# A change to a kernel

A Trainium2 kernel in raw Bass. Each change is traced through the code before it is run; then its result is given, and at the end why.

## The inputs

From the reference program:

~~~python
D_MODEL = 2048
BATCH = 1
SEQ = 256
DEPTH = 1
HEAD_DIM = 128
N_ATTN_HEADS = 8
ATTN_WIDTH = N_ATTN_HEADS * HEAD_DIM
N_CONV_GROUPS = 8
CONV_CH = N_CONV_GROUPS * HEAD_DIM
MIX_WIDTH = ATTN_WIDTH + CONV_CH
IN_COLS = 3 * ATTN_WIDTH + 2 * CONV_CH
CONV_K = 31
MOBA_BLOCK = 256
MOBA_TOPK = 3
Q_CHUNK = 128
D_FF = -(-8 * D_MODEL // (3 * 256)) * 256
N_MOD = 6
RMS_EPS = 1e-6
LN_EPS = 1e-5
NEG_INF = -1e30
CTX_LEN = 256
GRID_W = 64
N_MIXERS = 3
MIXER_NA = 0
MIXER_GMLP = 1
MIXER_CONV = 2
NA_HEADS = 16
HEAD_DIM_2 = D_MODEL // NA_HEADS
WIN_H = 8
WIN_W = 16
QROWS = 2
GM_WIDTH = 2 * D_MODEL
GM_GROUPS = 16
GM_GROUP_DIM = GM_WIDTH // GM_GROUPS
GM_CHUNK = 128
FFN_DIM = 5504
EPS = 1e-6
_drawn_inputs = setup_inputs
def setup_inputs(seed=0):
    out = dict(first_inputs(seed))
    for name, value in second_inputs(seed + 1).items():
        if name != "x":
            out[name + "_2"] = value
    return out
def setup_inputs(seed=0):
    import zlib
    import numpy as np
    out = dict(_drawn_inputs(seed))
    spreads = {}
    factors = {'mix_pre_g': 8.0,
     'mix_post_g': 8.0,
     'conv_b': 5.942,
     'conv_ln_g': 8.0,
     'conv_ln_b': 8.0,
     'ffn_pre_g': 7.252,
     'ffn_post_g': 8.0,
     'norm_mix_g_2': 8.0,
     'b_ada_2': 3.362,
     'na_q_g_2': 8.0,
     'na_k_g_2': 8.0,
     'na_rpb_2': 8.0,
     'ffn_conv_b_2': 42.974,
     'norm_ffn_g_2': 8.0}
    for name, (base, spread) in spreads.items():
        noise = np.random.default_rng([zlib.crc32(name.encode()), seed]).standard_normal(out[name].shape)
        drawn = base * np.exp(spread * noise) if base else spread * noise
        out[name] = __import__('jax').numpy.asarray(drawn.astype(out[name].dtype))
    for name, factor in factors.items():
        out[name] = (out[name] * factor).astype(out[name].dtype)
    return out
~~~

## The kernel

This version passes the check below. Parts that the changes do not touch are left out, as marked.

~~~python
from contextlib import ExitStack
import concourse.bass as bass
from concourse import mybir
F32 = mybir.dt.float32
F32R = mybir.dt.float32r
ALU = mybir.AluOpType
ACT = mybir.ActivationFunctionType
AX = mybir.AxisListType.X
P = 128
D = 2048
KD = D // P
SEQ = 256
NT = SEQ // P
HD = 128
C = 512
GH = C // HD
TILE = 1024
RING = 4
CT = KD * C // TILE
H1 = 8
TAPS = 31
FF1 = 5632
FF2 = 5504
NCH = FF1 // C
# ... lines 25 to 37 left out
T_OUT1 = T_QKV1 + 6 * CT
T_FF1 = T_OUT1 + 2 * KD
T_DOWN1 = T_FF1 + 2 * NCH * CT
T_QKV2 = T_DOWN1 + 2 * (FF1 // P)
T_OUT2 = T_QKV2 + 12 * CT
# ... lines 43 to 45 left out
UNITS = 2 * KD
def program(nc, ins, out):
    ctx = ExitStack()
    with ctx:
# ... lines 50 to 55 left out
        tmp = at("tmp", [P, D], 16 * KB)
# ... lines 57 to 67 left out
        acc0 = at("acc0", [P, D], 112 * KB)
        acc1 = at("acc1", [P, D], 120 * KB)
# ... lines 70 to 83 left out
        E = 176 * KB
# ... lines 85 to 105 left out
        acc_s = at("acc_s", [P, D], 160 * KB)
# ... lines 107 to 119 left out
        sums = at("sums", [P, C], E + 24 * KB)
# ... lines 121 to 123 left out
        ones = at("ones", [P, P], S0 + 512)
        vecs = at("vecs", [P, 112], S0 + 1024)
# ... lines 126 to 129 left out
        cols = at("cols", [P, 10, KD], S0 + 4064)
# ... lines 131 to 136 left out
        ps = ctx.enter_context(nc.psum_tensor("ps", [P, 8, C], F32))
# ... lines 138 to 142 left out
        def sem(name):
            return ctx.enter_context(nc.semaphore(name))
# ... lines 145 to 147 left out
        tile_used = sem("tile_used")
# ... lines 149 to 158 left out
        ada_used = sem("ada_used")
        acc_clear = sem("acc_clear")
        acc_bias = [sem(f"acc_bias{i}") for i in range(3)]
# ... lines 162 to 171 left out
        tr_done = [sem(f"tr_done{i}") for i in range(2)]
        tr_free = [sem(f"tr_free{i}") for i in range(2)]
        pair_free = [sem(f"pair_free{i}") for i in range(3)]
# ... lines 175 to 216 left out
        act_step = sem("act_step")
        M, m = {}, 0
        for name, n in (("vec", 2), ("start", 8), ("a_g1", 4), ("a_sh2", 2), ("att1a", 4), ("a_sh2b", 2),
                        ("ln", 1), ("att1", 4), ("a_sc2", 1), ("x2", 4), ("a_g2", 2),
                        ("b_sh1", 2), ("b_sc1", 2), ("lat", 4), ("ctx", 4),
                        ("qkv2", 14), ("b_sh2", 1), ("qkv2b", 10), ("att2", 4), ("b_sc2", 1), ("x7", 4),
                        ("b_g2", 2), ("end", 0)):
            M[name] = m
            m += n
        USE0 = {"a0": 0, "k1": 1, "gate1": 3, "qkv2": 3 + NCH, "gate2": 11 + NCH}
        USE1 = {"g": 0, "v1": 2, "up1": 4, "kc2": 4 + NCH, "up2": 8 + NCH}
        USE2 = {"a1": 0, "q1": 1, "ff1": 3, "qkv2": 3 + NCH}
        F_OUT1, F_DOWN1 = 0, KD
        F_OUT2 = F_DOWN1 + 2 * (FF1 // P)
        F_DOWN2 = F_OUT2 + KD
# ... lines 232 to 238 stand in the diff
        def down_parts(K):
            return K // 4, -(-K // 4) + 4
        UNITS1 = 16
        PER_GROUP = 2 * GH
# ... lines 243 to 284 left out
        def _(sp):
# ... lines 286 to 291 left out
            def tile_rows(T, j, w, row, half):
                s = j % RING
                src = w[bass.ds(row, P), half * TILE:(half + 1) * TILE]
                sp.wait_ge(lo_ready, T + j + 1)
                sp.dma_start(raw[:, s, :], src).then_inc(raw_landed[s], 16)
            def unit(w, sec, n, row, half):
# ... lines 298 to 311 stand in the diff
                tile_rows(T0, m, w, order[m % KD] * P, m // KD)
# ... lines 313 to 331 left out
                def one(i, j):
                    if j < CT:
                        tile_cols(T0 + CT + i * (2 * CT), j, w_u, j, off + i * C)
                    else:
                        tile_cols(T0 + CT + i * (2 * CT), j, w_g, j - CT, i * C + C)
                return one
            one = gate_up(T_FF1, w_gate, w_up1, 0)
            for j in range(CT):
# ... lines 340 to 365 stand in the diff
                a, b = down_parts(K)
# ... lines 367 to 377 left out
                for j in range(2 * K // RING * RING, 2 * K):
# ... lines 379 to 385 stand in the diff
                        unit(ada2, 2, (i - start) * 2 + (UNITS * 8 + before + j // 2), (i - start) * P + before // 2 * P, j // 2)
                return one_unit
# ... lines 388 to 403 stand in the diff
                        qkv2(i, j)
                    elif i < 3:
                        qkv2(i + 1, j - 3 * CT)
# ... lines 407 to 414 stand in the diff
                out_tile(T_OUT2, m, w_o2, ORDER2)
            one = gate_up(T_FF2, w_up2, w_up2, FF2)
            for j in range(CT):
# ... lines 418 to 424 stand in the diff
            TT = T_FF2 + CT + LASTP * 2 * CT
# ... lines 426 to 445 left out
        def _(pool):
# ... lines 447 to 512 left out
            pool.wait_ge(acc_clear, 1)
            pool.dma_start(acc_s[0:1, :], ins["ada_b"][0:1, 4 * D:5 * D]).then_inc(scale_bias, 16)
            for u in range(UNITS):
                src = ins["ada_w"][0][u // 2 * P:(u // 2 + 1) * P, 4 * D + u % 2 * TILE:4 * D + (u % 2 + 1) * TILE]
                if u < 4:
                    pool.wait_ge(group_done, GROUPS - 2 + u // 2)
# ... lines 519 to 524 stand in the diff
                pool.wait_ge(tile_used, T_FF1 + RING + 10 + 8 * n)
# ... lines 526 to 534 left out
            link(pool.affine_select(out=v, in_=v, compare_op=ALU.is_gt, fill=NEG, base=WH - W,
# ... lines 536 to 541 stand in the diff
                pool.wait_ge(max_ready, i * PER_GROUP + (UNITS1 + u - 1))
                for r in range(2):
# ... lines 544 to 552 stand in the diff
            def link(ins_):
# ... lines 554 to 776 left out
            def out_tile(T0, order, m):
                hi(T0, m)
                if m < KD:
                    stage_hi(o_first(m)[0], order[m])
            def out_rest(T0, order, norm, phase):
                act.activation(stat[:, 61:62], ones[:, 0:1], ACT.Sqrt)
                for m in range(BESIDE + 1 + PER_GROUP, 2 * KD):
                    out_tile(T0, order, m)
                    if m == KD + (RING if norm else 2 * RING):
                        half_stats(norm, phase)
# ... lines 787 to 846 left out
                def one(m, k):
                    hi(T0, m)
                    stage_hi(f_hi[:, m % RING, :], k)
# ... lines 850 to 870 left out
            def columns_of_u(i, bank):
                act.wait_ge(ut_done, i + 2)
                act.activation(ff[:, bass.ds(i * GH, GH), :], ps[:, bank:bank + 2, :].rearrange("p b (g n) -> p (b g) n", g=2),
                               ACT.Copy).then_inc(pair_free[2], 1)
# ... lines 875 to 1016 left out
        def _(dve):
# ... lines 1018 to 1022 left out
            def lo(T, j):
                s = j % RING
                dve.wait_ge(hi_ready, T + (j + 1))
                dve.tensor_tensor(w_lo[:, s, :], raw[:, s, :], w_hi[:, s, :].bitcast(F32), ALU.subtract).then_inc(lo_ready, 1)
            def unit(n, k, half, vec, acc, then_ctx=None):
                dve.wait_ge(ada_landed[half], n * 8 + (16 - 8 * half - 40 * UNITS))
                dve.wait_ge(ada_used, n + 1)
                a = acc[:, half * TILE:(half + 1) * TILE]
                ins_ = dve.scalar_tensor_tensor(out=a, in0=ada[:, half, :], scalar=cact[:, bass.ds(k + vec * KD, 1)],
                                                in1=a, op0=ALU.mult, op1=ALU.add)
                if then_ctx is not None:
                    a2 = then_ctx[:, half * TILE:(half + 1) * TILE]
                    ins_ = dve.scalar_tensor_tensor(out=a2, in0=ada[:, half, :], scalar=cact[:, bass.ds(k + 2 * KD, 1)],
                                                    in1=a2, op0=ALU.mult, op1=ALU.add)
                ins_.then_inc(ada_used, 1)
            def scale_unit(u):
                dve.wait_ge(scale_landed[u % 4], 16 * (u // 4 + 1))
                dve.wait_ge(ada_used, UNITS * 4 + u + 1)
                a = acc_s[:, u % 2 * TILE:(u % 2 + 1) * TILE]
                dve.scalar_tensor_tensor(out=a, in0=scale_w[u // 2 % 2][:, u % 2, :], scalar=cact[:, u // 2:u // 2 + 1], in1=a,
                                         op0=ALU.mult, op1=ALU.add).then_inc(ada_used, 1)
            def clear(acc):
                dve.memset(acc[:, :], 0.0).then_inc(acc_clear, 1)
            def shift_cols(M_, idx):
                for b in range(2):
                    dve.wait_ge(tr_done[b], M_ + 1)
                    dve.tensor_copy(cols[:, idx, 8 * b:8 * b + 8], ps[:, 6 + b, 0:8]).then_inc(tr_free[b], 1)
            def scale_cols(M_, idx, g, bank=6):
                for b in range(2):
                    dve.wait_ge(tr_done[b], M_ + 1)
                    dve.scalar_tensor_tensor(out=cols[:, idx, 8 * b:8 * b + 8], in0=ps[:, bank + b, 0:8], scalar=1.0,
                                             in1=vecs[:, g + 8 * b:g + 8 * b + 8], op0=ALU.add, op1=ALU.mult)\
                        .then_inc(tr_free[b], 1)
            def gate_rows(M_, post=None):
                for c in range(4):
                    b = c % 2
                    dve.wait_ge(tr_done[b], M_ + c // 2 + 1)
# ... lines 1060 to 1070 left out
            def make_diag(n, slot):
                r = rows_rstd(n)
                dve.tensor_scalar(diag[:, slot, :], ident[:, :], r, None, ALU.mult).then_inc(xn_ready, 1)
# ... lines 1074 to 1244 left out
            def second_scale(n):
                if n == 2:
                    dve.wait_ge(scale_bias, 16)
                if n in (2, 3, 4, 5, 7):
                    scale_unit((2, 3, 4, 5, 7).index(n))
# ... lines 1250 to 1308 left out
            def turn(n, phase, Tend, bufs, n0, m_, after=lambda: None, beside=lambda n: None):
# ... lines 1310 to 1320 left out
                r = rows_rstd(n)
# ... lines 1322 to 1331 stand in the diff
                rows(0)
# ... lines 1333 to 1345 left out
            def out_rest(T0, F0, order, norm, phase, units=lambda m: None):
                units(BESIDE + PER_GROUP)
                for m in range(BESIDE + 1 + PER_GROUP, 2 * KD):
                    out_tile(T0, F0, order, m)
                    if m == KD + RING + 1:
                        half_gated(norm, phase, out_bufs)
                    units(m)
            def out_tile(T0, F0, order, m):
                lo(T0, m)
                if m < KD:
                    stage_lo(F0 + m, o_lo[:, m, :], o_hi[:, m, :], order[m])
# ... lines 1357 to 1370 left out
            def later_sc2(m):
                if m in SC2_OUT:
                    scale_unit(SC2_LN + 2 + len(SC2_ATT) + m - SC2_OUT[0])
            softmax(PER_GROUP, M["att1"], NT, causal, None, beside_out1, tight=True)
# ... lines 1375 to 1390 stand in the diff
                dve.wait_ge(ut_done, i + 1)
                for t in range(NT):
# ... lines 1393 to 1398 stand in the diff
                    unit(i * 12 + (UNITS * 5 + u), i * 6 + u // 2, u % 2, 0, acc0)
# ... lines 1400 to 1403 left out
            gate_up_1(0, 2, u_g2)
# ... lines 1405 to 1416 stand in the diff
                    unit(i * 8 + (UNITS * 6 + u - 24), i * 4 + (u // 2 - 12), u % 2, 1, acc1, tmp)
# ... lines 1418 to 1431 stand in the diff
                if n in FIRST_ROWS:
# ... lines 1433 to 1438 left out
            def down_tile(T0, F0, m, k, i=0):
                lo(T0 + i * RING, m)
                stage_lo(F0 + m + i * RING, f_lo[:, m % RING, :], f_hi[:, m % RING, :], k)
            def down_phase(T0, F0, K, loops, norm, phase, middle=lambda m: None, after_first=lambda: None):
# ... lines 1443 to 1456 left out
                for m in range(2 * K // RING * RING, 2 * K):
# ... lines 1458 to 1469 stand in the diff
                        unit(i * 2 + (UNITS * 8 + before - 2 * start + j // 2), i + (before // 2 - start), j // 2, 1, acc1)
                return one_unit
# ... lines 1472 to 1481 stand in the diff
                    n = 6 + int(m == FF1 // P + RING + 8)
                    dve.wait_ge(std_ready, n + 1)
# ... lines 1484 to 1491 stand in the diff
                    dve.tensor_copy(acc0[:, c * C:(c + 1) * C], ps[:, c, :]).then_inc(g1_read, 1)
# ... lines 1493 to 1496 left out
            dve.wait_ge(acc_bias[1], 64)
# ... lines 1498 to 1548 left out
            for m in range(2, BESIDE):
                stage_lo(F_OUT2 + m, o_lo[:, m, :], o_hi[:, m, :], ORDER2[m])
# ... lines 1551 to 1558 stand in the diff
            dve.wait_ge(acc_bias[0], 32)
            dve.tensor_copy(stat[:, 62:63], stat[:, 63:64]).then_inc(ff_ready, 1)
            def z_sum(pair, i, groups=GH):
                dve.wait_ge(zlo_ready, 2 * i + (pair + 1))
                z = z_of[pair][:, 0:groups, :]
                dve.tensor_tensor(z, ps[:, 4 * pair:4 * pair + groups, 0:SEQ], z, ALU.add).then_inc(pair_free[pair], 1)
# ... lines 1565 to 1638 left out
        def _(pe):
            pe.sem_inc(lo_ready, RING)
            pe.sem_inc(tile_used, RING)
            pe.sem_inc(ada_used, 2 + 4 * UNITS)
            pe.sem_inc(ut_done, 1)
            for s in pair_free:
                pe.sem_inc(s, 1)
# ... lines 1646 to 1652 stand in the diff
                    if j == 0:
                        pe.wait_ge(pair_free[pair], use + 1)
                    if ready is not None and hi_ is hc_hi:
                        pe.wait_ge(hlo_ready, ready)
                    for kk in range(2):
# ... lines 1658 to 1660 left out
                        for t in ts:
# ... lines 1662 to 1682 stand in the diff
                if j == 0:
                    pe.wait_ge(pair_free[pair], use + 1)
# ... lines 1685 to 1713 left out
            def to_columns(src, m_, groups=GH):
                for b in range(2):
                    bank_free(b, m_)
                    for g in range(2 * b, min(2 * b + 2, groups)):
                        for t in range(NT):
# ... lines 1719 to 1732 stand in the diff
                    bank_free(b, m_ + c // 2)
                    pe.matmul(ps[:, 6 + b, :], ones[:, :], acc[:, c * C:(c + 1) * C], start=True, stop=True)\
                        .then_inc(tr_done[b], 1)
# ... lines 1736 to 1910 left out
            for i in range(2):
# ... lines 1912 to 1920 left out
                def qkv_written():
                    pe.wait_ge(pair_free[2], i + (USE2["q1"] + 2))
                    pe.wait_ge(pair_free[0], i + (USE0["k1"] + 2))
                    pe.wait_ge(pair_free[1], i + (USE1["v1"] + 2))
                mixer_columns(T + CT, 0, i + USE0["k1"])
                for n in range(CT):
                    if n == 4:
                        conv_mean()
                    chunk_tile(T, 2 * CT, n, [(*lat, 1, i + USE1["v1"])])
# ... lines 1930 to 1936 stand in the diff
                    a = slice(t * P, (t + 1) * P)
                    for c in range(2):
# ... lines 1939 to 1977 stand in the diff
            for g in range(H1):
                mm = pe.matmul(ps[:, 7, 0:SEQ], mean1[:, :], sq_ln[:, g * SEQ:(g + 1) * SEQ], start=(g == 0), stop=(g == H1 - 1))
            mm.then_inc(tr_done[1], 1)
            out_first(T_OUT1, F_OUT1, None, range(1, 2))
            attention(PER_GROUP, M["att1"], NT, qkv_written, lambda u: out_tile(T_OUT1, F_OUT1, BESIDE + u), tight=True)
# ... lines 1983 to 1991 stand in the diff
                for g in range(GH):
                    for t in range(NT):
# ... lines 1994 to 2029 stand in the diff
                                pe.wait_ge(pair_free[second[0]], second[1] + 1)
# ... lines 2031 to 2040 stand in the diff
                last_rows(T0 + m, lambda j: (f_hi[:, (m + j) % RING, :], f_lo[:, (m + j) % RING, :], F0 + m + j))
            def last_u():
                for b in range(2):
# ... lines 2044 to 2059 stand in the diff
                    bank_free(b, M["ctx"] + e)
                    for k in range(2):
                        kk = 4 * e + 2 * b + k
                        for t in range(NT):
                            mm = pe.transpose(ps[:, 6 + b, (k * NT + t) * P:(k * NT + t + 1) * P],
                                              ctx_n[t][:, kk * P:(kk + 1) * P], ident[:, :])
                    mm.then_inc(tr_done[b], 1)
            def b_g1_sums():
                pe.wait_ge(ada_used, 2 + 9 * UNITS)
                for c in range(4):
# ... lines 2070 to 2076 stand in the diff
                    pe.wait_ge(pair_free[2], i * 2 + (USE2["qkv2"] + 2))
                    to_columns(nat_a, Mb)
                def k_columns():
                    pe.wait_ge(pair_free[0], i * 2 + (USE0["qkv2"] + 2))
                    to_columns(nat_b, Mb + 1)
                    pe.wait_ge(pair_free[1], i + (USE1["kc2"] + 2))
                    to_columns(nat_a, Mb + 2)
                def v_written():
# ... lines 2085 to 2106 stand in the diff
                pe.wait_ge(pair_free[1], i + (USE1["up2"] + 2))
# ... lines 2108 to 2119 left out
            wide_chunk(T, CT, 0, i + USE0["gate2"] + 1, TAILC)
# ... lines 2121 to 2127 stand in the diff
        "ffn_w_up_2", "ffn_conv_w_2", "ffn_conv_b_2", "ffn_w_down_2"]
# ... lines 2129 to 2133 left out
    arrays, ins = {}, {}
# ... lines 2135 to 2137 left out
        ins[name] = nc.dram_tensor(f"in_{name}", a.shape, mybir.dt.from_np(a.dtype), kind="ExternalInput").ap()
# ... lines 2139 to 2142 left out
~~~

## The check

Each version is built for the chip and then run in the instruction-level simulator with its race detector on. The run must end, and the outputs must be finite and agree with the reference within bounds. A version can fail by a data race, a semaphore race, a deadlock, NaN or inf, wrong values, a read of memory that it has not written, or a refusal by the build. The simulator fills memory that was never written with NaN and refuses most reads of bytes that still belong to an earlier tile. The race detector takes semaphore waits and drains, with what follows from them, as order. Queue order serves between TensorE's matmuls and transposes, except in the row-tile case below; on another engine it does not order a compute instruction's write after an earlier compute instruction's read, whatever the distance. It also counts as data races, when nothing orders them, two engines on one PSUM bank and 32-partition quadrant, reads included; two matmuls from different row tiles of one tiling mode into one bank and quadrant; and two Pool instructions in which different Q7 cores both read or both write the same 16 partitions, the cores being counted from each operand's start partition. A wait on an engine's compute instruction covers its earlier compute instructions. Most reads of SBUF or PSUM bytes last written under another tensor's name are refused, padding included.

## Change 1, to the kernel above

~~~diff
--- before.py
+++ after.py
@@ -232,7 +232,7 @@
         ORDER1 = [*range(GH), *range(H1, KD), *range(GH, H1)]
         ORDER2 = list(range(KD))
         BESIDE = 3
-        G1_MIDDLE = (44, 45, 46, 47, 50, 52, 54, 56, 57, 58)
+        G1_MIDDLE = (44, 45, 46, 47, 50, 52, 53, 54, 55, 56, 57, 58)
         PH_OUT1, PH_DOWN1, PH_OUT2, PH_DOWN2 = range(4)
         ROWS_TURN = ((1, 0), (1, 1), (0, 0), (0, 1), (1, 2), (0, 2), (1, 3), (0, 3))
         ROWS_PLAIN = tuple((1 - o, e) for e in range(4) for o in range(NT))
@@ -298,14 +298,9 @@
                 src = w[bass.ds(row, P), sec * D + half * TILE:sec * D + (half + 1) * TILE]
                 sp.wait_ge(ada_used, n + 1)
                 sp.dma_start(ada[:, half, :], src).then_inc(ada_landed[half], 16)
-            def bias_row(n, which, b, sec):
-                acc = (acc0, acc1, tmp)[which]
-                sp.wait_ge(acc_clear, n)
-                sp.dma_start(acc[0:1, :], b[0:1, sec * D:(sec + 1) * D]).then_inc(acc_bias[which], 16)
             w_in, w_out1, w_gate, w_up1, w_down1 = (ins[k][0] for k in ("w_in", "w_out", "w_gate", "w_up", "w_down"))
             w_qkv, w_o2, w_up2, w_down2 = (ins[k][0] for k in ("na_w_qkv_2", "na_w_o_2", "ffn_w_up_2", "ffn_w_down_2"))
             ada1, ada2 = ins["ada_w"][0], ins["w_ada_2"][0]
-            b1, b2 = ins["ada_b"], ins["b_ada_2"]
             def ag_col(i, g):
                 return (3 + g) * H1 * HD + C * i
             def out_tile(T0, m, w, order):
@@ -340,26 +335,28 @@
                 tile_cols(T_FF1, j, w_gate, j, 0)
             for j in range(3):
                 one(0, j)
-            bias_row(2, 0, b1, 5)
+            def ff1_tile(i, n):
+                j = n + 3
+                if j < 2 * CT:
+                    one(i, j)
+                else:
+                    one(i + 1, j - 2 * CT)
             def ff1_loop(start, end, w=None, sec=0, n0=0, per=8, row0=0):
                 with sp.Fori(start, end) as i:
                     for n in range(2 * CT):
-                        j = n + 3
-                        if j < 2 * CT:
-                            one(i, j)
-                        else:
-                            one(i + 1, j - 2 * CT)
+                        ff1_tile(i, n)
                         if w is not None:
                             for u in range((n + 1) * per // 16, (n + 2) * per // 16):
                                 unit(w, sec, n0 + (i - start) * per + u, (i - start) * (per // 2 * P) + row0 + u // 2 * P, u % 2)
             ff1_loop(0, 2, ada1, 5, UNITS * 5, per=12)
             ff1_loop(2, 3, ada1, 5, UNITS * 5 + 24, row0=12 * P)
-            bias_row(3, 1, b2, 0)
-            bias_row(4, 2, b2, 0)
             ff1_loop(3, 7, ada2, 0, UNITS * 6)
-            bias_row(5, 1, b2, 1)
-            bias_row(6, 2, b2, 1)
-            ff1_loop(7, NCH - 1, ada2, 1, UNITS * 7)
+            for n in range(2 * CT):
+                ff1_tile(7, n)
+                if n in (7, 9, 11, 13):
+                    u = (n - 7) // 2
+                    unit(ada2, 1, UNITS * 7 + u, u // 2 * P, u % 2)
+            ff1_loop(8, NCH - 1, ada2, 1, UNITS * 7 + 4, row0=2 * P)
             for j in range(3, CT):
                 one(NCH - 1, j)
             def down(T0, w, K, loops, middle=lambda m: None):
@@ -379,7 +376,10 @@
                     tile_rows(T0, j, w, (j - K) * P, 1)
             def u_sc1(i, j):
                 if j % 2:
-                    unit(ada2, 1, i * 2 + (UNITS * 7 + 24 - 2 + j // 2), i * P + 11 * P, j // 2)
+                    unit(ada2, 1, i * 2 + (UNITS * 7 + 20 - 2 + j // 2), i * P + 9 * P, j // 2)
+            def u_g1_first(i, j):
+                if j >= 2:
+                    unit(ada2, 2, UNITS * 8 + j - 2, 0, j - 2)
             def u_g1(before, start):
                 def one_unit(i, j):
                     if j % 2:
@@ -388,16 +388,15 @@
             def u_g1_middle(m):
                 if m in G1_MIDDLE:
                     u = G1_MIDDLE.index(m)
-                    unit(ada2, 2, UNITS * 8 + 8 + u, (8 + u) // 2 * P, u % 2)
+                    unit(ada2, 2, UNITS * 8 + 6 + u, (6 + u) // 2 * P, u % 2)
             a, b = down_parts(FF1 // P)
             down(T_DOWN1, w_down1, FF1 // P,
-                 [(1, 5, u_sc1), (5, 6, lambda i, j: None), (6, 7, lambda i, j: bias_row(7, 1, b2, 2) if j == 3 else None),
-                  (7, a, u_g1(0, 7)), (b, 2 * (FF1 // P) // RING, u_g1(8 + len(G1_MIDDLE), b))], u_g1_middle)
+                 [(1, 7, u_sc1), (7, 8, lambda i, j: None), (8, 9, u_g1_first), (9, a, u_g1(2, 9)),
+                  (b, 2 * (FF1 // P) // RING, u_g1(6 + len(G1_MIDDLE), b))], u_g1_middle)
             def qkv2(i, j):
                 tile_cols(T_QKV2 + i * (3 * CT), j, w_qkv, j % CT, i * C + j // CT * D)
             for n in range(CT + 3):
                 qkv2(0, n)
-            bias_row(8, 1, b2, 3)
             for i in range(4):
                 for j in range(CT + 3 if i == 0 else 3, 3 * CT + 3):
                     if j < 3 * CT:
@@ -407,8 +406,6 @@
                     else:
                         out_tile(T_OUT2, j - 3 * CT, w_o2, ORDER2)
                     u = j - 3 - CT
-                    if u == 0 and i == 2:
-                        bias_row(9, 1, b2, 4)
                     if u >= 0:
                         unit(ada2, 3 + i // 2, UNITS * 9 + i * 16 + u, (i % 2 * 8 + u // 2) * P, u % 2)
             for m in range(3, 2 * KD):
@@ -418,7 +415,6 @@
                 tile_cols(T_FF2, j, w_up2, j, 0)
             for j in range(3):
                 one(0, j)
-            bias_row(10, 0, b2, 5)
             ff1_loop(0, 4, ada2, 5, UNITS * 11)
             ff1_loop(4, NCH - 2)
             LASTP = NCH - 2
@@ -519,6 +515,13 @@
                 else:
                     pool.wait_ge(ada_used, UNITS * 4 + u - 1)
                 pool.dma_start(scale_w[u // 2 % 2][:, u % 2, :], src).then_inc(scale_landed[u % 4], 16)
+            def bias_row(n, which, b, sec):
+                acc = (acc0, acc1, tmp)[which]
+                pool.wait_ge(acc_clear, n)
+                pool.dma_start(acc[0:1, :], ins[b][0:1, sec * D:(sec + 1) * D]).then_inc(acc_bias[which], 16)
+            bias_row(2, 0, "ada_b", 5)
+            bias_row(3, 1, "b_ada_2", 0)
+            bias_row(4, 2, "b_ada_2", 0)
             pool.wait_ge(x_ready, NT)
             pool.wait_ge(table_landed, 16 * (H2 + TABLE_PARTS))
             for n in range(TABLE_PARTS):
@@ -536,6 +539,10 @@
                                     pattern=[[0, H2 * DR], [-1, GRID - W]], channel_multiplier=1))
             pool.dma_start(skew_d, skew_s[:, :, :]).then_inc(table_landed, 16)
             pool.wait_ge(table_landed, 16 * TABLE_DMAS)
+            bias_row(5, 1, "b_ada_2", 1)
+            bias_row(6, 2, "b_ada_2", 1)
+            bias_row(7, 1, "b_ada_2", 2)
+            bias_row(8, 1, "b_ada_2", 3)
             pool.wait_ge(hlo_ready, 32)
             def unit_bias(i, u):
                 c = u % 2
@@ -544,9 +551,14 @@
                     src = skew_d[:, bass.ds(i * (GH * DR) + (u // 2 * DR + ROWS - 1 - 2 * c - r), ROWS), :]
                     pool.dma_start(bias_t[r * GRID:(r + 1) * GRID, c, :],
                                    src.rearrange("p a b -> p (a b)")).then_inc(bias_landed[c], 16)
-            with pool.Fori(0, 4) as i:
+            with pool.Fori(0, 2) as i:
                 for u in range(PER_GROUP):
                     unit_bias(i, u)
+            bias_row(9, 1, "b_ada_2", 4)
+            with pool.Fori(2, 4) as i:
+                for u in range(PER_GROUP):
+                    unit_bias(i, u)
+            bias_row(10, 0, "b_ada_2", 5)
         @block.scalar
         def _(act):
             steps = [0]
@@ -1322,10 +1334,10 @@
                 part(1, 0, r)
                 part(1, 1, r)
                 lo(Tend, 0)
+                make_diag(n + 1, 1)
                 dve.wait_ge(tile_used, Tend + RING)
                 dve.wait_ge(y_read, 2 * phase + 2)
                 gated(0, scr)
-                make_diag(n + 1, 1)
                 r = rows_rstd(n + 2)
                 part(0, 0, r)
                 lo(Tend, 1)
@@ -1375,16 +1387,18 @@
             out_rest(T_OUT1, F_OUT1, ORDER1, True, PH_OUT1, later_sc2)
             scale_cols(M["a_sc2"], 2, 64, 4)
             turn(2, PH_OUT1, T_FF1, out_bufs, 8, M["x2"])
+            def gate_up_1_once(i, units):
+                T = T_FF1 + CT + i * (2 * CT)
+                for n in range(CT):
+                    lo(T, n + 3)
+                    units(i, n)
+                up_act(i)
+                for n in range(CT, 2 * CT):
+                    lo(T, n + 3)
+                    units(i, n)
             def gate_up_1(start, end, units):
                 with dve.Fori(start, end) as i:
-                    T = T_FF1 + CT + i * (2 * CT)
-                    for n in range(CT):
-                        lo(T, n + 3)
-                        units(i, n)
-                    up_act(i)
-                    for n in range(CT, 2 * CT):
-                        lo(T, n + 3)
-                        units(i, n)
+                    gate_up_1_once(i, units)
             def up_act(i):
                 dve.wait_ge(tile_used, T_FF1 + 2 * CT + RING + i * (2 * CT))
                 dve.wait_ge(pair_free[0], i + (USE0["gate1"] + 2))
@@ -1393,6 +1407,8 @@
                     s = dve.tensor_tensor(u_tok[:, t, :], ps[:, 2 + t, :], sig[:, t, :], ALU.mult)
                 s.then_inc(pair_free[1], 1)
             clear(acc0)
+            clear(acc1)
+            clear(tmp)
             dve.wait_ge(acc_bias[0], 16)
             def u_g2(i, n):
                 for u in range((n + 1) * 12 // 16, (n + 2) * 12 // 16):
@@ -1405,12 +1421,8 @@
             gate_up_1(2, 3, u_g2_last)
             dve.wait_ge(post_landed, 32)
             gate_rows(M["a_g2"], post2)
-            def clear_both(n0, n1):
-                clear(acc1)
-                clear(tmp)
-                dve.wait_ge(acc_bias[1], n0)
-                dve.wait_ge(acc_bias[2], n1)
-            clear_both(16, 16)
+            for n in (1, 2):
+                dve.wait_ge(acc_bias[n], 16)
             def u_sh1(i, n):
                 if n % 2 == 0:
                     u = n // 2
@@ -1418,14 +1430,26 @@
             gate_up_1(3, 5, u_sh1)
             dve.wait_ge(table_landed, 16 * TABLE_DMAS)
             gate_up_1(5, 7, u_sh1)
-            shift_cols(M["b_sh1"], 5)
-            shift_cols(M["b_sh1"] + 1, 7)
-            clear_both(32, 32)
+            def u_sc1_first(i, n):
+                if n == 3:
+                    shift_cols(M["b_sh1"], 5)
+                    shift_cols(M["b_sh1"] + 1, 7)
+                if n == 4:
+                    clear(acc1)
+                if n == 5:
+                    clear(tmp)
+                if n == 8:
+                    dve.wait_ge(acc_bias[1], 32)
+                    dve.wait_ge(acc_bias[2], 32)
+                if n in (8, 10, 12, 14):
+                    u = (n - 8) // 2
+                    unit(UNITS * 7 + u, u // 2, u % 2, 1, acc1, tmp)
             def u_sc1(i, n):
                 if n % 2 == 0:
                     u = n // 2
-                    unit(i * 8 + (UNITS * 7 + u - 56), i * 4 + (u // 2 - 28), u % 2, 1, acc1, tmp)
-            gate_up_1(7, NCH - 1, u_sc1)
+                    unit(i * 8 + (UNITS * 7 + u - 60), i * 4 + (u // 2 - 30), u % 2, 1, acc1, tmp)
+            gate_up_1_once(7, u_sc1_first)
+            gate_up_1(8, NCH - 1, u_sc1)
             T = T_FF1 + CT + (NCH - 1) * 2 * CT
             FIRST_ROWS = (2, 3, 4)
             def first_row(n, F0):
@@ -1458,12 +1482,16 @@
                     down_tile(T0, F0, m, m - K)
             def d_sc1(i, j):
                 if j % 2:
-                    unit(i * 2 + (UNITS * 7 + 24 - 2 + j // 2), i + 11, j // 2, 1, acc1, tmp)
+                    unit(i * 2 + (UNITS * 7 + 20 - 2 + j // 2), i + 9, j // 2, 1, acc1, tmp)
             def d_sc1_cols(i, j):
-                if j == 3:
+                if j == 0:
                     scale_cols(M["b_sc1"], 4, 80)
                     scale_cols(M["b_sc1"] + 1, 6, 80)
                     clear(acc1)
+                if j == 2:
+                    dve.wait_ge(acc_bias[1], 48)
+                if j >= 2:
+                    unit(UNITS * 8 + j - 2, 0, j - 2, 1, acc1)
             def d_g1(before, start):
                 def one_unit(i, j):
                     if j % 2:
@@ -1472,10 +1500,7 @@
             def d_g1_middle(m):
                 if m in G1_MIDDLE:
                     u = G1_MIDDLE.index(m)
-                    unit(UNITS * 8 + 8 + u, (8 + u) // 2, u % 2, 1, acc1)
-            def d_bias(i, j):
-                if j == 3:
-                    dve.wait_ge(acc_bias[1], 48)
+                    unit(UNITS * 8 + 6 + u, (6 + u) // 2, u % 2, 1, acc1)
             def d_ctx(m):
                 d_g1_middle(m)
                 if m in (FF1 // P + RING + 6, FF1 // P + RING + 8):
@@ -1484,8 +1509,8 @@
                     dve.reciprocal(stat[:, 36 + n:37 + n], stat[:, 32 + n:33 + n]).then_inc(ctx_std, 1)
             a, b = down_parts(FF1 // P)
             down_phase(T_DOWN1, F_DOWN1, FF1 // P,
-                       [(1, 5, d_sc1), (5, 6, d_sc1_cols), (6, 7, d_bias), (7, a, d_g1(0, 7)),
-                        (b, 2 * (FF1 // P) // RING, d_g1(8 + len(G1_MIDDLE), b))], True, PH_DOWN1, d_ctx)
+                       [(1, 7, d_sc1), (7, 8, lambda i, j: None), (8, 9, d_sc1_cols), (9, a, d_g1(2, 9)),
+                        (b, 2 * (FF1 // P) // RING, d_g1(6 + len(G1_MIDDLE), b))], True, PH_DOWN1, d_ctx)
             def b_g1_rows():
                 for c in range(4):
                     dve.wait_ge(g1_sums, c + 1)
@@ -1551,8 +1576,10 @@
             out_tile(T_OUT2, F_OUT2, ORDER2, BESIDE)
             softmax(3 * PER_GROUP + UNITS1, M["att2"], 2 * NT, bias_t, 3 * (32 * GH),
                     lambda u: out_tile(T_OUT2, F_OUT2, ORDER2, BESIDE + 1 + u), tight=True)
-            scale_cols(M["b_sc2"], 8, 96)
-            out_rest(T_OUT2, F_OUT2, ORDER2, False, PH_OUT2)
+            def b_sc2_cols(m):
+                if m == BESIDE + PER_GROUP + 3:
+                    scale_cols(M["b_sc2"], 8, 96)
+            out_rest(T_OUT2, F_OUT2, ORDER2, False, PH_OUT2, b_sc2_cols)
             boundary(12, PH_OUT2, T_FF2, out_bufs)
             first_chunk(T_FF2, 32, M["x7"])
             clear(acc0)
@@ -1646,7 +1673,7 @@
             def bank_free(b, m_):
                 if not (isinstance(m_, int) and m_ == 0):
                     pe.wait_ge(tr_free[b], m_)
-            def chunk_tile(T, j0, j, targets, width=C, early=False, ts=range(NT), ready=None):
+            def chunk_tile(T, j0, j, targets, width=C, early=False, ts=range(NT), ready=None, between=iter(())):
                 s = (j0 + j) % RING
                 pe.wait_ge(lo_ready, T + (j0 + j + 1 + RING))
                 for (hi_, lo_, pair, use) in targets:
@@ -1662,21 +1689,25 @@
                             o = ps[:, 2 * pair + t, 0:width]
                             a = slice(t * P, (t + 1) * P)
                             pe.matmul(o, hi_[:, k, a], wh, start=(k == 0), stop=False)
+                            next(between, None)
                             pe.matmul(o, hi_[:, k, a], wl, start=False, stop=False)
+                            next(between, None)
                             mm = pe.matmul(o, lo_[:, k, a], wh, start=False, stop=(k == KD - 1))
+                            next(between, None)
                     if early:
                         mm.then_inc(early_done, 1)
                         early = False
                 if 0 in ts:
                     mm.then_inc(tile_used, 1)
-            def chunk(T, j0, targets, width=C, middle=None, last=None, rows_ready=None):
+            def chunk(T, j0, targets, width=C, middle=None, last=None, rows_ready=None, between=iter(())):
                 for j in range(CT):
                     if j == 4 and middle is not None:
                         middle()
                     if j == CT - 1 and last is not None:
                         chunk_tile(T, j0, j, last, width, True)
                     else:
-                        chunk_tile(T, j0, j, targets, width, ready=None if rows_ready is None else rows_ready + j // 2 * 2 + 2)
+                        chunk_tile(T, j0, j, targets, width, ready=None if rows_ready is None else rows_ready + j // 2 * 2 + 2,
+                                   between=between)
             def columns_tile(T, j0, j, pair, use, width=C):
                 s = (j0 + j) % RING
                 pe.wait_ge(lo_ready, T + (j0 + j + 1 + RING))
@@ -1719,14 +1750,18 @@
                             mm = pe.transpose(ps[:, 6 + b, (g % 2 * NT + t) * P:(g % 2 * NT + t + 1) * P],
                                               src[:, t, g * P:(g + 1) * P], ident[:, :])
                     mm.then_inc(tr_done[b], 1)
-            def sum_columns(acc, m_, bank=6):
-                for b in range(2):
-                    bank_free(b, m_)
-                    for k in range(8):
-                        kk = 8 * b + k
-                        mm = pe.matmul(ps[:, bank + b, k:k + 1], acc[:, kk * P:(kk + 1) * P], ones[:, 0:1],
-                                       start=True, stop=True)
-                    mm.then_inc(tr_done[b], 1)
+            def column_sums(*sums, bank=6):
+                for acc, units_, m_ in sums:
+                    pe.wait_ge(ada_used, 2 + units_)
+                    for b in range(2):
+                        bank_free(b, m_)
+                        for k in range(8):
+                            kk = 8 * b + k
+                            mm = pe.matmul(ps[:, bank + b, k:k + 1], acc[:, kk * P:(kk + 1) * P], ones[:, 0:1],
+                                           start=True, stop=True)
+                            if k == 7:
+                                mm.then_inc(tr_done[b], 1)
+                            yield
             def sum_rows(m_, acc=acc0):
                 for c in range(4):
                     b = c % 2
@@ -1930,7 +1965,7 @@
                     mixer_rest(T + 2 * CT + n)
                 if i == 0:
                     attention(0, M["att1a"], NT, qkv_written, lambda u: columns_tile(T, 3 * CT, u, 2, USE2["q1"] + 1))
-            def row_product(T, s, fh, fl, half, first, last, ts, hold=None):
+            def row_product(T, s, fh, fl, half, first, last, ts, hold=None, between=iter(())):
                 for t in ts:
                     if hold is not None:
                         pe.wait_ge(pair_free[hold[t][0]], hold[t][1] + 1)
@@ -1939,39 +1974,43 @@
                         o = ps[:, 4 * t + 2 * half + c, :]
                         wh, wl = w_hi[:, s, c * C:(c + 1) * C], w_lo[:, s, c * C:(c + 1) * C]
                         pe.matmul(o, fh[:, a], wh, start=first, stop=False)
+                        next(between, None)
                         pe.matmul(o, fh[:, a], wl, start=False, stop=False)
+                        next(between, None)
                         mm = pe.matmul(o, fl[:, a], wh, start=False, stop=last)
+                        next(between, None)
                 return mm
-            def last_rows(T, operands):
+            def last_rows(T, operands, between=iter(())):
                 for t in (1, 0):
                     for j in range(RING):
                         fh, fl, F = operands(j)
                         if t:
                             pe.wait_ge(flo_ready, F + 1)
                             pe.wait_ge(lo_ready, T + (j + 1 + RING))
-                        mm = row_product(T, (T + j) % RING, fh, fl, 1, False, j == RING - 1, (t,))
+                        mm = row_product(T, (T + j) % RING, fh, fl, 1, False, j == RING - 1, (t,),
+                                         between=between if j else iter(()))
                         if t == 0:
                             mm.then_inc(tile_used, 1)
                     if t:
                         mm.then_inc(later_done, 1)
             def out_operands(F0, m):
                 return *o_first(m % KD), F0 + m % KD
-            def out_tile(T0, F0, m, hold=None):
+            def out_tile(T0, F0, m, hold=None, between=iter(())):
                 fh, fl, F = out_operands(F0, m)
                 pe.wait_ge(flo_ready, F + 1)
                 pe.wait_ge(lo_ready, T0 + (m + 1 + RING))
-                row_product(T0, m % RING, fh, fl, m // KD, m % KD == 0, m % KD == KD - 1, range(NT), hold).then_inc(tile_used, 1)
+                row_product(T0, m % RING, fh, fl, m // KD, m % KD == 0, m % KD == KD - 1, range(NT), hold, between)\
+                    .then_inc(tile_used, 1)
             def out_first(T0, F0, hold, ms=range(BESIDE)):
                 for m in ms:
                     out_tile(T0, F0, m, hold if m == 0 else None)
-            def out_rest(T0, F0, m_, late=lambda: None):
+            def out_rest(T0, F0, m_, first=iter(()), last=iter(())):
                 for m in range(BESIDE + PER_GROUP, 2 * KD - RING):
                     if m == KD:
                         for b in range(2):
                             pe.wait_ge(tr_free[b], m_)
-                    out_tile(T0, F0, m)
-                late()
-                last_rows(T0 + 2 * KD - RING, lambda j: out_operands(F0, 2 * KD - RING + j))
+                    out_tile(T0, F0, m, between=first)
+                last_rows(T0 + 2 * KD - RING, lambda j: out_operands(F0, 2 * KD - RING + j), last)
             out_first(T_OUT1, F_OUT1, ((0, USE0["k1"] + 2), (2, USE2["q1"] + 2)), range(1))
             pe.wait_ge(sq_ready, 1)
             bank_free(1, M["ln"])
@@ -1983,9 +2022,8 @@
             def second_scale():
                 pe.wait_ge(half_read, 2)
                 pe.wait_ge(half_squares, 2)
-                pe.wait_ge(ada_used, 2 + 5 * UNITS)
-                sum_columns(acc_s, M["a_sc2"], 4)
-            out_rest(T_OUT1, F_OUT1, M["a_sc2"], second_scale)
+                yield from column_sums((acc_s, 5 * UNITS, M["a_sc2"]), bank=4)
+            out_rest(T_OUT1, F_OUT1, M["a_sc2"], last=second_scale())
             turn(T_FF1, (*lat, 0, USE0["gate1"]), M["x2"], 2, 8)
             def columns_of_u(i, bank):
                 pe.wait_ge(pair_free[1], i + (USE1["up1"] + 2))
@@ -1994,36 +2032,36 @@
                         mm = pe.transpose(ps[:, bank + g // 2, (g % 2 * NT + t) * P:(g % 2 * NT + t + 1) * P],
                                           u_tok[:, t, g * P:(g + 1) * P], ident[:, :])
                 mm.then_inc(ut_done, 1)
+            def gate_up_1_once(i, between=iter(())):
+                T = T_FF1 + CT + i * (2 * CT)
+                def middle():
+                    pe.wait_ge(pair_free[2], i + (USE2["ff1"] + 1))
+                    columns_of_u(i, 4)
+                chunk(T, 0, [(*lat, 1, i + USE1["up1"])], between=between)
+                chunk(T, CT, [(*lat, 0, i + (USE0["gate1"] + 1))], middle=middle)
             def gate_up_1(start_, end):
                 with pe.Fori(start_, end) as i:
-                    T = T_FF1 + CT + i * (2 * CT)
-                    def middle():
-                        pe.wait_ge(pair_free[2], i + (USE2["ff1"] + 1))
-                        columns_of_u(i, 4)
-                    chunk(T, 0, [(*lat, 1, i + USE1["up1"])])
-                    chunk(T, CT, [(*lat, 0, i + (USE0["gate1"] + 1))], middle=middle)
+                    gate_up_1_once(i)
             gate_up_1(0, 3)
             pe.wait_ge(ada_used, 2 + 6 * UNITS)
             sum_rows(M["a_g2"])
             gate_up_1(3, 7)
-            pe.wait_ge(ada_used, 2 + 7 * UNITS)
-            sum_columns(acc1, M["b_sh1"])
-            sum_columns(tmp, M["b_sh1"] + 1)
-            gate_up_1(7, NCH - 1)
+            gate_up_1_once(7, column_sums((acc1, 7 * UNITS, M["b_sh1"]), (tmp, 7 * UNITS, M["b_sh1"] + 1)))
+            gate_up_1(8, NCH - 1)
             chunk(T_FF1 + CT + (NCH - 1) * 2 * CT, 0, [(*lat, 1, USE1["up1"] + NCH - 1)])
-            def down_tile(T0, F0, K, m, half, i=0, hold=None):
+            def down_tile(T0, F0, K, m, half, i=0, hold=None, between=iter(())):
                 j = m % RING
                 pe.wait_ge(flo_ready, F0 + m + 1 + i * RING)
                 pe.wait_ge(lo_ready, T0 + (m + 1 + RING) + i * RING)
                 row_product(T0, j, f_hi[:, j, :], f_lo[:, j, :], half, isinstance(i, int) and m in (0, K),
-                            isinstance(i, int) and m == K - 1, range(NT), hold).then_inc(tile_used, 1)
+                            isinstance(i, int) and m == K - 1, range(NT), hold, between).then_inc(tile_used, 1)
             def down_phase(T0, F0, K, m_, first, second, ends, beside=lambda: None):
                 b = -(-(K + 1) // RING)
                 for m in range(RING):
                     down_tile(T0, F0, K, m, 0, hold=first if m == 0 else None)
                     if m == 2:
                         beside()
-                for start, end, after in ends:
+                for start, end, between in ends:
                     if start == b:
                         for m in range(RING * ((K - 1) // RING), RING * b):
                             if m == K:
@@ -2031,10 +2069,13 @@
                                 for bank in range(2):
                                     pe.wait_ge(tr_free[bank], m_)
                             down_tile(T0, F0, K, m, m // K)
+                    if between is not None:
+                        for j in range(RING):
+                            down_tile(T0, F0, K, RING * start + j, 0, between=between)
+                        continue
                     with pe.Fori(start, end) as i:
                         for j in range(RING):
                             down_tile(T0, F0, K, j, start // b, i)
-                    after()
                 for m in range((2 * K - RING) // RING * RING, 2 * K - RING):
                     down_tile(T0, F0, K, m, 1)
                 m = 2 * K - RING
@@ -2044,16 +2085,13 @@
                     bank_free(b, M["b_sc1"])
                 columns_of_u(NCH - 1, 6)
             def first_scale():
-                pe.wait_ge(ada_used, 2 + 8 * UNITS)
                 pe.wait_ge(pair_free[2], USE2["ff1"] + NCH + 1)
-                sum_columns(acc1, M["b_sc1"])
-                sum_columns(tmp, M["b_sc1"] + 1)
-            none = lambda: None
+                yield from column_sums((acc1, 8 * UNITS, M["b_sc1"]), (tmp, 8 * UNITS, M["b_sc1"] + 1))
             K = FF1 // P
             down_phase(T_DOWN1, F_DOWN1, K, M["lat"], ((0, USE0["gate1"] + NCH), (2, USE2["ff1"] + NCH - 1)),
                        (1, USE1["up1"] + NCH),
-                       [(1, 5, first_scale), (5, (K - 1) // RING, none), (-(-(K + 1) // RING), (2 * K - RING) // RING, none)],
-                       last_u)
+                       [(1, 7, None), (7, 8, first_scale()), (8, (K - 1) // RING, None),
+                        (-(-(K + 1) // RING), (2 * K - RING) // RING, None)], last_u)
             def ctx_rows(e):
                 pe.wait_ge(ctx_scaled, NT)
                 for b in range(2):
@@ -2070,7 +2108,7 @@
                     pe.matmul(ps[:, c, :], ones[:, :], acc1[:, c * C:(c + 1) * C], start=True, stop=True).then_inc(g1_sums, 1)
             turn(T_QKV2, (*lat, 2, USE2["qkv2"]), M["lat"], 4, 16, b_g1_sums, ctx_rows)
             pe.wait_ge(g1_read, 4)
-            def qkv2(i, shift=0, following=True):
+            def qkv2(i, shift=0, following=True, between=iter(())):
                 T = T_QKV2 + i * (3 * CT)
                 Mb = i * 7 + (M["qkv2"] + shift)
                 def q_columns():
@@ -2085,22 +2123,18 @@
                     pe.wait_ge(pair_free[0], i * 2 + (USE0["qkv2"] + 3))
                 both_k = [(*lat, 0, i * 2 + USE0["qkv2"]), (*con, 1, i + USE1["kc2"])]
                 both_v = [(*lat, 2, i * 2 + (USE2["qkv2"] + 1)), (*con, 0, i * 2 + (USE0["qkv2"] + 1))]
-                chunk(T, CT, both_k, middle=q_columns, last=both_k, rows_ready=24)
+                chunk(T, CT, both_k, middle=q_columns, last=both_k, rows_ready=24, between=between)
                 chunk(T, 2 * CT, both_v, middle=k_columns, last=both_v[::-1])
                 if following:
                     attention(i * PER_GROUP + UNITS1, Mb + 3, 2 * NT, v_written,
                               lambda u: chunk_tile(T, 3 * CT, u, [(*lat, 2, i * 2 + (USE2["qkv2"] + 2))]))
             with pe.Fori(0, 2) as i:
                 qkv2(i)
-            pe.wait_ge(ada_used, 2 + 10 * UNITS)
-            sum_columns(acc1, M["b_sh2"])
-            qkv2(2, 1)
+            qkv2(2, 1, between=column_sums((acc1, 10 * UNITS, M["b_sh2"])))
             qkv2(3, 1, False)
             out_first(T_OUT2, F_OUT2, ((0, USE0["qkv2"] + 8), (2, USE2["qkv2"] + 8)), range(2))
-            attention(3 * PER_GROUP + UNITS1, M["att2"], 2 * NT, none, lambda u: out_tile(T_OUT2, F_OUT2, BESIDE + u), tight=True)
-            pe.wait_ge(ada_used, 2 + 11 * UNITS)
-            sum_columns(acc1, M["b_sc2"])
-            out_rest(T_OUT2, F_OUT2, M["x7"])
+            attention(3 * PER_GROUP + UNITS1, M["att2"], 2 * NT, lambda: None, lambda u: out_tile(T_OUT2, F_OUT2, BESIDE + u), tight=True)
+            out_rest(T_OUT2, F_OUT2, M["x7"], first=column_sums((acc1, 11 * UNITS, M["b_sc2"])))
             first_chunk(T_FF2, lambda *a: wide_tile(*a, 0, USE0["gate2"]), M["x7"], 6, 32)
             def second_gate(i):
                 pe.wait_ge(ada_used, 2 + 12 * UNITS)
@@ -2121,7 +2155,7 @@
             wide_chunk(T + 2 * CT, 0, 1, i + 1 + USE1["up2"], TAILC)
             K = FF2 // P
             down_phase(T_DOWN2, F_DOWN2, K, M["end"], ((0, USE0["gate2"] + NCH), (1, USE1["up2"] + NCH)), (1, USE1["up2"] + NCH),
-                       [(1, (K - 1) // RING, none), (-(-(K + 1) // RING), (2 * K - RING) // RING, none)])
+                       [(1, (K - 1) // RING, None), (-(-(K + 1) // RING), (2 * K - RING) // RING, None)])
 _INS = ["x", "c", "ada_w", "ada_b", "mix_pre_g", "mix_post_g", "w_in", "conv_w", "conv_b", "conv_ln_g", "conv_ln_b",
         "w_out", "ffn_pre_g", "ffn_post_g", "w_gate", "w_up", "w_down", "c_2", "ctx_2", "c_ctx_2", "norm_mix_g_2",
         "norm_ffn_g_2", "w_ada_2", "b_ada_2", "na_w_qkv_2", "na_q_g_2", "na_k_g_2", "na_rpb_2", "na_w_o_2",
~~~

### Trace

1. Hunks in order.
- G1_MIDDLE gains 53 and 55, so it goes from 10 to 12 entries.
- SP: `bias_row` goes; `ff1_tile` appears; trip 7 of the first gate/up is unrolled with units at n = 7, 9, 11, 13; later ada units are renumbered (`20`, `9*P`, `u_g1_first`, `6 + u`).
- Pool: `bias_row` for acc0, acc1, tmp, waiting on `acc_clear` and incrementing `acc_bias`; the bias-table loop is split in two.
- DVE turn: `make_diag` (diag slot 1, `xn_ready`) moves before `gated`.
- DVE gate/up: `gate_up_1_once`; `clear(acc1)` and `clear(tmp)` move earlier; `u_sc1_first` holds both `shift_cols`, two clears, the bias waits and four units.
- DVE down: units renumbered, `d_sc1_cols` moves to trip 8, and `scale_cols(M["b_sc2"])` moves into `out_rest`.
- PE: a `between` generator is pulled by `next` after each matmul; `column_sums` replaces `sum_columns`, on banks 6, 7 (or 4, 5), with `tr_done`, `tr_free`, `ada_used`; four call sites.

2. Unit counts, since SP and DVE must agree. sc1: four units in trip 7 (numbers 224 to 227), then trips 8 and 9 (NCH = 5632/512 = 11, loop end 10) with 8 each, 228 to 243. SP's down loop gives 2i + 224 + 20 - 2 + j//2: at i = 1, j = 1 that is 244, and at i = 6, j = 3 it is 255. DVE's `d_sc1` has the same expression, and row (9 + i) at i = 1 is 10, right for unit 20. DVE in trip 8: 8·8 + 224 - 60 = 228, row 32 - 30 = 2; SP's `row0=2*P` agrees. g1: two units in trip 8, then `before` = 2 from trip 9. K = 44, so `down_parts` gives a = 11, b = 15; trips 9 and 10 give 4, total 6. The middle adds 12, making 18, and trips 15 to 21 add 14, making 32. Everything adds up.

3. Bias numbering. DVE clears acc_s, acc0, acc1, tmp, so `acc_clear` reaches 1, 2, 3, 4, and pool waits for 2, 3, 4. The next clears are 5 and 6 (trip 7), 7 (`d_sc1_cols`), 8, 9, 10. acc1 receives rows 3, 5, 7, 8, 9, so `acc_bias[1]` reads 16, 32, 48, 64, 80. The DVE waits printed (16, 32, 48, 64) fit. Pool issues rows 2, 3, 4 before its later waits on `tile_used`, so the first three do not hang on those. What used tmp and acc1 just before the early clears is in lines left out.

4. `make_diag(n + 1, 1)` moves ahead of `gated(0, scr)` and of the wait on `tile_used`. The readers of diag slot 1, and how the consumers count `xn_ready`, stand in lines left out; nothing is concluded.

5. The generator. `column_sums` issues one matmul per `next`, then yields; each sum takes 2 × 8 = 16 pulls. The default `iter(())` is always empty, so sharing it is harmless. Its matmuls read SBUF and write PSUM, legal for the TensorEngine, in banks apart from those of the chunk's pairs 0 to 2 (0 to 5). The Trainium skill's PSUM page ties `first_mm` to the bank and quadrants written, so an accumulation open in another bank keeps its bits. Fine.

6. Call site one: `gate_up_1_once(7, column_sums((acc1, 7 * UNITS, M["b_sh1"]), (tmp, 7 * UNITS, M["b_sh1"] + 1)))`. In `chunk_tile` the pulls per tile are 2 (kk) × 2 (t) × 3 = 12, with one target. Tile 0 makes pulls 1 to 12. Tile 1 makes pulls 13 to 24. Pulls 1 to 16 are the acc1 sum, so it ends four matmuls into tile 1. Its first wait, `ada_used` ≥ 2 + 224, is met by DVE's sh1 units of trips 3 to 6. Pull 17, still inside tile 1, starts the tmp sum with `bank_free(0, M["b_sh1"] + 1)`, that is `pe.wait_ge(tr_free[0], M["b_sh1"] + 1)`. Who gives that increment?

7. It comes from `shift_cols(M["b_sh1"], 5)`, whose copy ends in `.then_inc(tr_free[b], 1)`. By the numbering (`M` counts one increment per bank per step, and `bank_free` skips only 0) there is no earlier increment to spare. On DVE that call is in `u_sc1_first` at `n == 3`, and `gate_up_1_once` runs `lo(T, n + 3)` before `units(i, n)`. So it follows lo(T,3), lo(T,4), lo(T,5) and lo(T,6), with the same T = T_FF1 + CT + 7·2·CT as PE's.

8. Can lo(T,6) finish while PE stands in tile 1? It waits `hi_ready` ≥ T + 7, the ACT-side conversion of tile 6 into `w_hi[:, 6 % 4 = 2, :]`. PE's tile 2 reads that same slot: `s = (j0 + j) % RING`. The ACT wait in `hi` is left out, but tile 6 cannot be put into slot 2 until PE has read tile 2; with `tile_used` preloaded by RING that is tile_used ≥ T + 7, which tile 2 supplies. Were there no such wait, the four-slot ring would be an open overwrite in the passing kernel. Tile 2 comes after tile 1 on PE's queue, which does not pass the semaphore wait. lo(T,5) too needs tile 1 complete, and tile 1's `mm.then_inc(tile_used, 1)` lies after pull 17. So DVE stops at lo(T,5), before n = 2's units, and never reaches n = 3.

9. The cycle: PE tile 1 waits for `tr_free[0]`; DVE waits for `hi_ready` of tile 5; ACT waits for `tile_used` of tile 1; tile 1 is unfinished on PE. Does slack elsewhere break it? SP only feeds raw tiles; the `shift_cols` call has no second site. Old code issued the first sum, then the second, between trips, with DVE calling `shift_cols` before the next trip's lo, so the same wait was satisfied there. The hang stands on every schedule.

10. Call site two for comparison: `first_scale()` in down trip 7, tiles 28 to 31, again 12 pulls a tile. The second sum blocks in tile 29. DVE's `scale_cols` is at trip 8, j = 0, by tile 32, needing only tile 28 to be used, assuming the unseen loop calls the unit after its own tile. That one can progress, and shows the lead that site one lacks. In `qkv2(2, 1, ...)` there is a single sum, with no second bank wait. The b_sc2 sum in `out_rest` and the a_sc2 sum in `last_rows` are single too.

11. Weighing: the trip 7 wait is certain on the printed lines, given the four-slot ring. Possible races around the moved `make_diag` and the earlier clears of acc1 and tmp rest on hidden lines and rank below. The forecast is a deadlock in trip 7 of the first gate/up phase, with PE waiting on `tr_free[0]` for the tmp sum.

Verdict before the run: it deadlocks (chance of passing: 6 in 100).

### Result

The version deadlocked.

~~~text
DeadlockException: Deadlock detected!
simulate(): machine quiescent with 53 timeline(s) still parked — deadlock:
  core 0 I-14504: parked on SemWait { wait: SyncWait { sync_type: semaphore, id: 143, ant_name: Some("tr_free0"), wait_mode: sem_ge_imm, wait_value: Some(35), wait_reg: None }, receive_overhead_ns: 29 }
  core 0 I-2842: parked on SemWait { wait: SyncWait { sync_type: semaphore, id: 126, ant_name: Some("acc_clear"), wait_mode: sem_ge_imm, wait_value: Some(5), wait_reg: None }, receive_overhead_ns: 8 }
  core 0 I-4120: parked on SemWait { wait: SyncWait { sync_type: semaphore, id: 106, ant_name: Some("tile_used"), wait_mode: sem_ge_reg, wait_value: None, wait_reg: Some("Activation_tmp_4117") }, receive_overhead_ns: 8 }
[cut]
~~~

## Trying a fix

Steps 6 to 9 found this: `tr_free0` at 35 is `M["b_sh1"] + 1`, pull 17's wait. `acc_clear` at 5 is Pool's `bias_row(5, ...)`, behind the same stop. The first `shift_cols` must precede lo(T,5), so n == 1 serves; the other three call sites have no such cycle.

~~~diff
--- before.py
+++ after.py
@@ -1432,6 +1432,7 @@
             gate_up_1(5, 7, u_sh1)
             def u_sc1_first(i, n):
+                if n == 1:
+                    shift_cols(M["b_sh1"], 5)
                 if n == 3:
-                    shift_cols(M["b_sh1"], 5)
                     shift_cols(M["b_sh1"] + 1, 7)
                 if n == 4:
~~~

At n == 1 DVE has done lo(T,4), which needs only tile 0 used, and pull 16 in tile 1 needs nothing later. The copy frees both banks, so the tmp sum ends at pull 32 in tile 2, before n == 3. Both clears still follow their sums, and every count is unchanged. The remaining risk is a fault the deadlock hid: the early clears of acc1 and tmp, or the moved `make_diag`, which rest on left-out lines. Chance of passing: 80 in 100.

The patched version passed the check.

The run confirms that nothing else fails the check; the patched version was not run on a chip. The patch cures the fault with both sums kept and interleaved; it gives up only DVE's later first `shift_cols`, at `n == 3`. "the other three call sites" is false: `column_sums` has five calls, so four others, and none needs mending. "must precede lo(T,5)" rests on ACT's `hi`, which is left out. The hunks the cause does not touch were not tested alone.

## Why change 1 failed

The rule comes from the code's own waits. A wait that one engine meets in the middle of a tile can be satisfied by another engine only from a point that it reaches without that tile being released through the ring.

Before the change the two sums stood between trips 6 and 7. PE held no part-read tile at either sum, and DVE called `shift_cols` before any further `lo`.

A chip would hang too: the cycle lies in the kernel's own waits, and the Trainium skill's hang guide lists unsatisfiable semaphore waits as a cause of hangs. Not run there.

The trace in hindsight. The forecast was right, and by the real cause. Steps 6 to 8 decided it, with the cycle that step 9 draws from them.

Step 1, "four call sites", is false: the diff has five calls of `column_sums`, for a_sc2, b_sh1, b_sc1, b_sh2 and b_sc2. Step 5, "in banks apart from those of the chunk's pairs 0 to 2 (0 to 5)", is false for the a_sc2 sum: it uses banks 4 and 5, safe because `last_rows` writes 2, 3, 6 and 7 and `second_scale` first waits for `half_read` and `half_squares`. Step 9, "SP only feeds raw tiles", is false: in trip 7 SP also issues `unit(ada2, 1, ...)`. Step 10, "no second bank wait", is false: each sum waits for both banks, at one threshold.

Steps 7 and 8 rested partly on left-out lines (`tr_free` counts, ACT's `hi`); the message and the passing run support both. The doubts about `make_diag` and the early clears of acc1 and tmp did not bear out in the check: the patched version keeps both and passed.

To carry over. When work that waits on another engine is moved from between loop trips into a trip, count at which tile each of its waits falls, and check that the engine which satisfies it can get there without that tile or a later one being consumed through the ring.
